# A change to a kernel

A Trainium2 kernel in raw Bass. Each change is traced through the code before it is run; then its result is given, and at the end why.

## The inputs

From the reference program:

~~~python
D_MODEL = 2048
BATCH = 1
SEQ = 512
DEPTH = 1
HEAD_DIM = 64
ATTN_GROUPS = ((128, 1), (512, 4), (2048, 16))
N_ATTN_GROUPS = len(ATTN_GROUPS)
ATTN_HEADS_PER_GROUP = 8
ATTN_HEADS = N_ATTN_GROUPS * ATTN_HEADS_PER_GROUP
ATTN_WIDTH = ATTN_HEADS * HEAD_DIM
ATTN_OUT_WIDTH = ATTN_HEADS_PER_GROUP * HEAD_DIM
ALIBI_MAX_BIAS = 8.0
RWKV_HEADS = 16
RWKV_WIDTH = RWKV_HEADS * HEAD_DIM
DECAY_LORA = 64
ICLR_LORA = 64
GATE_LORA = 160
N_DIRS = 2
N_BRANCHES = 2
RWKV_IN_WIDTH = 3 * RWKV_WIDTH + DECAY_LORA + ICLR_LORA + GATE_LORA
IN_WIDTH = 3 * ATTN_WIDTH + RWKV_IN_WIDTH + N_BRANCHES * D_MODEL
FFN_HIDDEN = -(-8 * D_MODEL // (3 * 256)) * 256
RMS_EPS = 1e-6
GN_EPS = 64e-5
L2_EPS = 1e-12
NEG_INF = -1e30
kernel_name = 'hybrid_dilated_attn_rwkv7_swiglu'
_drawn_inputs = setup_inputs
def setup_inputs(seed: int = 0) -> dict:
    key = jax.random.key(seed)
    ks = jax.random.split(key, 26)
    f32 = jnp.float32
    def nrm(k, shape, scale):
        return jax.random.normal(k, shape, f32) * scale
    L, C = DEPTH, RWKV_WIDTH
    ramp = jnp.linspace(-6.0, -1.0, C, dtype=f32)
    return {
        'x': nrm(ks[0], (BATCH, SEQ, D_MODEL), 1.0),
        'norm1_w': 1.0 + nrm(ks[1], (L, D_MODEL), 0.05),
        'w_in': nrm(ks[2], (L, D_MODEL, IN_WIDTH), D_MODEL ** -0.5),
        'b_gate': nrm(ks[3], (L, N_BRANCHES, D_MODEL), 0.1),
        'q_norm_w': 1.0 + nrm(ks[4], (L, HEAD_DIM), 0.05),
        'k_norm_w': 1.0 + nrm(ks[5], (L, HEAD_DIM), 0.05),
        'shift_mu_prev': jax.random.uniform(ks[6], (L, RWKV_IN_WIDTH), f32, 0.0, 0.5),
        'shift_mu_next': jax.random.uniform(ks[7], (L, RWKV_IN_WIDTH), f32, 0.0, 0.5),
        'decay_w0': ramp + nrm(ks[8], (L, N_DIRS, C), 0.1),
        'decay_w2': nrm(ks[9], (L, N_DIRS, DECAY_LORA, C), 0.5 * DECAY_LORA ** -0.5),
        'iclr_a0': nrm(ks[10], (L, N_DIRS, C), 0.1),
        'iclr_a2': nrm(ks[11], (L, N_DIRS, ICLR_LORA, C), 0.5 * ICLR_LORA ** -0.5),
        'gate_g2': nrm(ks[12], (L, GATE_LORA, C), GATE_LORA ** -0.5),
        'k_k': 0.85 + nrm(ks[13], (L, C), 0.05),
        'k_a': 1.0 + nrm(ks[14], (L, C), 0.05),
        'r_k': nrm(ks[15], (L, RWKV_HEADS, HEAD_DIM), 0.1),
        'ln_x_w': 1.0 + nrm(ks[16], (L, C), 0.05),
        'ln_x_b': nrm(ks[17], (L, C), 0.02),
        'w_branch_attn': nrm(ks[18], (L, ATTN_OUT_WIDTH, D_MODEL), ATTN_OUT_WIDTH ** -0.5),
        'w_branch_rwkv': nrm(ks[19], (L, C, D_MODEL), C ** -0.5),
        'w_out': nrm(ks[20], (L, D_MODEL, D_MODEL), D_MODEL ** -0.5),
        'norm2_w': 1.0 + nrm(ks[21], (L, D_MODEL), 0.05),
        'w_ffn_gate': nrm(ks[22], (L, D_MODEL, FFN_HIDDEN), D_MODEL ** -0.5),
        'w_ffn_up': nrm(ks[23], (L, D_MODEL, FFN_HIDDEN), D_MODEL ** -0.5),
        'w_ffn_down': nrm(ks[24], (L, FFN_HIDDEN, D_MODEL), FFN_HIDDEN ** -0.5),
    }
def setup_inputs(seed=0):
    import zlib
    import numpy as np
    out = dict(_drawn_inputs(seed))
    spreads = {}
    factors = {'b_gate': 4.112,
     'q_norm_w': 8.0,
     'k_norm_w': 8.0,
     'decay_w2': 4.689,
     'iclr_a0': 4.052,
     'k_k': 4.098,
     'k_a': 2.991,
     'ln_x_w': 3.573,
     'ln_x_b': 8.0}
    for name, (base, spread) in spreads.items():
        noise = np.random.default_rng([zlib.crc32(name.encode()), seed]).standard_normal(out[name].shape)
        drawn = base * np.exp(spread * noise) if base else spread * noise
        out[name] = __import__('jax').numpy.asarray(drawn.astype(out[name].dtype))
    for name, factor in factors.items():
        out[name] = (out[name] * factor).astype(out[name].dtype)
    return out
~~~

## The kernel

This version passes the check below. Parts that the changes do not touch are left out, as marked.

~~~python
from contextlib import ExitStack
import numpy as np
import concourse.bass as bass
from concourse import mybir
F32 = mybir.dt.float32
F32R = mybir.dt.float32r
ALU = mybir.AluOpType
ACT = mybir.ActivationFunctionType
AX = mybir.AxisListType
P = 128
SEQ, D_MODEL = 512, 2048
TT = SEQ // P
KD = D_MODEL // P
HEAD_DIM = 64
# ... lines 15 to 18 left out
RW = 1024
NPAIR = RW // P
# ... lines 21 to 30 left out
ROW_ATTN, ROW_RKV = 0, 3 * ATTN_WIDTH
ROW_SW = ROW_RKV + 3 * RW
ROW_IC = ROW_SW + 2 * RW
ROW_GATE = ROW_IC + 2 * RW
ROW_MIX = ROW_GATE + RW
ROW_KK = ROW_MIX + 2 * D_MODEL
ROW_BONUS = ROW_KK + RW
ROW_END = ROW_BONUS + RW
CH = 64
NCH = SEQ // CH
NQ = 4
HALF = 32
PARAMS = {}
# ... lines 44 to 51 left out
N_PARAM_A = PARAMS["w0"][0]
# ... lines 53 to 55 left out
def two_faced(nc, ctx, name, shape):
    with nc.sbuf_tensor(name + "_rounded", shape, F32R) as rounded:
        pass
    return rounded, ctx.enter_context(nc.sbuf_tensor(name + "_plain", shape, F32))
def weight_stream(nc, ctx, g, tag=""):
    g.w_raw = [ctx.enter_context(nc.sbuf_tensor(f"w_raw{s}{tag}", [P, KD, P], F32)) for s in range(2)]
    g.w_hi = [ctx.enter_context(nc.sbuf_tensor(f"w_hi{s}{tag}", [P, KD, P], F32R)) for s in range(2)]
    g.w_lo = [ctx.enter_context(nc.sbuf_tensor(f"w_lo{s}{tag}", [P, KD, P], F32R)) for s in range(2)]
    g.w_landed = [nc.alloc_semaphore(f"w_landed{s}{tag}") for s in range(2)]
    g.w_hi_ready = nc.alloc_semaphore(f"w_hi_ready{tag}")
    g.w_lo_ready = nc.alloc_semaphore(f"w_lo_ready{tag}")
    g.w_used = nc.alloc_semaphore(f"w_used{tag}")
# ... lines 68 to 72 left out
        self.slot, self.loads = c % 2, loads
    def count(self, back=0):
        return self.outer * self.outer_per + self.it * self.per + (self.c - back + 1)
    def slot_count(self, back=0):
        return (self.outer * (8 * self.outer_per) + self.it * (8 * self.per)
                + 16 * ((self.c - back) // 2 + 1 + self.loads))
def load_slab(sp, g, n, parts):
    if n.c >= 2:
        sp.wait_ge(g.w_lo_ready, n.count(2))
    at = 0
    for i, (k, view) in enumerate(parts):
        ins = sp.dma_start(g.w_raw[n.slot][:, at:at + k, :], view)
# ... lines 85 to 98 left out
    ins = None
# ... lines 100 to 103 left out
        ins = pe.matmul(bank, wh, hi[:, ka, :], start=False, stop=stop and j == len(ks) - 1)
    return ins
def param(g, name, i=0, n=1):
    at = PARAMS[name][0] + i
# ... lines 108 to 158 left out
def phase_setup(nc, g, a, xt):
    with ExitStack() as ctx:
        sb = lambda n, s, d=F32: ctx.enter_context(nc.sbuf_tensor(n, s, d))
# ... lines 162 to 179 left out
        zeroed, const_ready, ssq_ready, ms_ready = sem("zeroed"), sem("const_ready"), sem("ssq_ready"), sem("ms_ready")
# ... lines 181 to 186 left out
        def rows(name, src, n, lo_row=0):
            at = PARAMS[name][0] + lo_row
            t, at = (rows_a, at) if at < N_PARAM_A else (rows_b, at - N_PARAM_A)
# ... lines 190 to 193 left out
        for nm, key in (("mu_prev", "shift_mu_prev"), ("mu_next", "shift_mu_next")):
            rows(nm, a[key][:, 0:26 * P].rearrange("l (k p) -> (l k) p", p=P), 26)
            at = PARAMS[nm][0] + 26
            row_loads.append((rows_a[at:at + 1, 0:32], a[key][:, 26 * P:26 * P + 32]))
        for nm, key in (("qn", "q_norm_w"), ("kn", "k_norm_w")):
            at = PARAMS[nm][0]
# ... lines 200 to 320 left out
def phase_project(nc, g, a, zt):
# ... lines 322 to 328 left out
    with ExitStack() as ctx:
        sb = lambda n, s, d=F32: ctx.enter_context(nc.sbuf_tensor(n, s, d))
# ... lines 331 to 359 left out
        with nc.Block() as block:
# ... lines 361 to 402 left out
            def _(act):
# ... lines 404 to 437 left out
                for base, n, _, _, norms, w in SECTIONS:
                    last = base + n == SEND
# ... lines 440 to 493 left out
            def _(dve):
# ... lines 495 to 517 left out
                def norm(base, i, j, norms, w, first):
# ... lines 519 to 531 left out
                    dve.scalar_tensor_tensor(out=out[st.slot][:, :], in0=raw[st.slot][:, :], scalar=param(g, w),
                                             in1=y[:, :], op0=ALU.mult, op1=ALU.mult).then_inc(g.out_ready, 1)
                def turn(base, i, norms, w, first=False):
                    for j in range(UN):
                        st = Step(base + j, i, UN)
                        drain(st, first and j < 2)
                        if not w:
                            slot_free(st)
                            dve.wait_ge(drained, st.count() - C0)
                            dve.tensor_copy(out[st.slot][:, :], raw[st.slot][:, :]).then_inc(g.out_ready, 1)
                        elif j:
                            norm(base, i, j - 1, norms, w, first and j - 1 < 2)
# ... lines 544 to 547 left out
                for base, n, _, _, norms, w in SECTIONS:
                    skip = 1 if base == C0 else 0
                    if skip:
                        turn(base, 0, norms, w, first=True)
                    with dve.Fori(0, n // UN - skip) as i:
                        turn(base + skip * UN, i, norms + skip * UN, w)
NUNIT = 2 * 2 * NCH
AHEAD = 4
NSET = AHEAD + 1
DECAY_SCALE = float(np.exp(np.float64(-0.5)))
N_SLAB = 3 * NPAIR
EARLY_GATES = 5
NGATE = 32 - EARLY_GATES
KH = KD // 2
RAW_RING, HI_RING = 5, 4
# ... lines 563 to 578 stand in the diff
    if not 0 <= n < NUNIT:
        return False
    return name not in ("ts", "st", "state") or (n // 2) % NCH < NCH - 1
def slot_counts(stages):
    counts, c = {}, 0
    for slot in SLOTS:
        for name, which in stages:
            n = unit_at(slot, which)
# ... lines 587 to 590 left out
PE_AT, DVE_AT, ACT_AT = (slot_counts(s) for s in (PE_SLOT, DVE_SLOT, ACT_SLOT))
def phase_scan(nc, g, a, zt, yt, nb, yb):
    w_in = a["w_in"].rearrange("l (k p) n -> (l p) k n", p=P)
    with ExitStack() as ctx:
        sb = lambda n, s, d=F32: ctx.enter_context(nc.sbuf_tensor(n, s, d))
# ... lines 596 to 598 left out
        gbank = [ctx.enter_context(nc.psum_tensor(f"gbank{b}", [P, SEQ], F32)) for b in range(2)]
        r_in, k_in, kk_in, sw_in, ic_in, v_in = (sb(n, [P, NQ, CH]) for n in ("r_in", "k_in", "kk_in", "sw_in", "ic_in", "v_in"))
        cum, ex, e_inv, b0 = (sb(n, [P, NQ, CH]) for n in ("cum", "ex", "e_inv", "b0"))
        e_in, e_ex = sw_in, ex
        a_bd, b_bd, k_bd, v_bd, ak_bd = (sb(n, [P, NQ, P]) for n in ("a_bd", "b_bd", "k_bd", "v_bd", "ak_bd"))
# ... lines 604 to 615 left out
        w_lo, w_raw = two_faced(nc, ctx, "gate_w", [P, RAW_RING * KH, P])
        w_hi = sb("gate_w_hi", [P, HI_RING * KH, P], F32R)
        gate = [sb(f"gate{i}", [P, SEQ]) for i in range(2)]
        b_in, bonus = sb("b_in", [P, 5, HS]), sb("bonus", [P, HS])
        made, taken_dve, taken_act = sem("scan_made"), sem("scan_taken_dve"), sem("scan_taken_act")
        zeroed, prep_chain, prep_ready = sem("scan_zeroed"), sem("prep_chain"), sem("prep_ready")
        landed, n_stored, y_stored = sem("in_landed"), sem("n_stored"), sem("y_stored")
# ... lines 623 to 626 left out
        w_landed = [sem(f"gate_w_landed{i}") for i in range(RAW_RING)]
        hi_ready, lo_ready, w_used, gate_taken = sem("gate_hi_ready"), sem("gate_lo_ready"), sem("gate_w_used"), sem("gate_taken")
        gate_stored = [sem(f"gate_stored{i}") for i in range(2)]
        b_landed, b_chain, b_summed, b_ready, b_stored = (sem(n) for n in ("b_landed", "b_chain", "b_summed", "b_ready", "b_stored"))
        N_ZERO = 5 + 2 + 2 + 2
        def place(n):
            it, s = divmod(n, 2)
            h, i = divmod(it, NCH)
            return s, h, (i * CH if s == 0 else SEQ - CH - i * CH)
        def ordered(t, s):
# ... lines 637 to 642 stand in the diff
            return w_hi[:, (h % HI_RING) * KH:(h % HI_RING + 1) * KH, :]
        with nc.Block() as block:
            @block.gpsimd
            def _(pool):
                for t in (a_bd, b_bd, k_bd, v_bd, ak_bd, w_bd, u_bd, *d_bd):
                    pool.memset(t[:, :, :], 0.0).then_inc(zeroed, 1)
                for t in low:
                    pool.memset(t[:, :, :], 0.0).then_inc(zeroed, 1)
                for it in range(NUNIT // 2):
# ... lines 652 to 654 left out
                    done = it * 61
                    pool.memset(m[:, :, :].rearrange("p i t -> p (i t)")[:, 0:HALF * HALF:HALF + 1], 1.0).then_inc(inv_chain, 1)
                    done += 1
                    for j in range(HALF - 2, 0, -1):
# ... lines 659 to 663 left out
                        pool.wait_ge(inv_chain, done + 1)
                        pool.tensor_tensor(m[:, 0:j, j + 1:HALF], m[:, 0:j, j + 1:HALF], st, ALU.add).then_inc(inv_chain, 1)
                        done += 2
                        pool.wait_ge(inv_chain, done)
                    pool.engine_nop().then_inc(inverted, 1)
            @block.sync
            def _(sp):
                def load(n):
                    s, h, at = place(n)
                    rows = lambda base: zt[base + h * (NQ * P):base + (h + 1) * (NQ * P), at:at + CH].rearrange("(q p) c -> p q c", p=P)
                    for dst, base in ((sw_in, ROW_SW + s * RW), (kk_in, ROW_KK), (ic_in, ROW_IC + s * RW), (k_in, ROW_RKV + RW),
                                      (r_in, ROW_RKV), (v_in, ROW_RKV + 2 * RW)):
                        sp.dma_start(dst[:, :, :], rows(base)).then_inc(landed, 16)
                def weights(h):
                    if h >= RAW_RING:
                        sp.wait_ge(w_used, h - RAW_RING + 1)
# ... lines 680 to 685 stand in the diff
                load(0)
                for h in range(1, 4):
# ... lines 688 to 696 stand in the diff
                        sp.dma_start(nb[it % 4, s].rearrange("q p t -> p q t"), n_sb[:, :, :]).then_inc(n_stored, 16)
                        if s == 1:
                            sp.wait_ge(n_stored, 16 * (v + 1))
                            if it >= 2:
                                sp.wait_ge(inv_stored[it % 2], 16 * (it // 2))
                            for z in S2:
                                src = nb[it % 4, z].rearrange("q (e i) t -> (q e) i t", e=2)
                                for hb in range(2):
# ... lines 705 to 721 stand in the diff
                        sp.dma_start(yb[it % 2], blocks[it % 2][:, :, :].rearrange("p i t -> p (i t)")).then_inc(inv_stored[it % 2], 16)
                        sp.wait_ge(inv_stored[it % 2], 16 * (it // 2 + 1))
                        for s in S2:
                            n = 2 * it + s
                            if n >= 2:
                                sp.wait_ge(made, PE_AT["x3", n - 2])
                            else:
                                sp.wait_ge(zeroed, N_ZERO)
                            for hb in range(2):
                                src = yb[it % 2, 8 * (2 * hb + s):8 * (2 * hb + s) + 8, :].rearrange("(q e) (i t) -> e i q t", e=2, t=HALF)
                                for e in range(2):
                                    at = CH * e + HALF * hb
                                    sp.dma_start(d_bd[s][at:at + HALF, :, at:at + HALF], src[e]).then_inc(d_landed[s], 16)
                            for e in range(2):
# ... lines 736 to 751 stand in the diff
                    sp.wait_ge(gate_stored[i], 16 * ((NGATE - i + 1) // 2))
            @block.scalar
            def _(act):
                def compact(dst, src, sem_taken):
                    act.copy(dst[0:CH, :, :], src[0:CH, :, 0:CH])
                    act.copy(dst[CH:P, :, :], src[CH:P, :, CH:P]).then_inc(sem_taken, 1)
                def spread(dst, src, sem_taken):
# ... lines 759 to 782 stand in the diff
                        if name == "x1":
                            act.wait_ge(made, PE_AT["x1", n])
                            act.copy(x1[:, :, :], bank[0][:, :, :]).then_inc(taken_act, 1)
                        elif name == "ta":
                            act.wait_ge(made, PE_AT["ta", n])
                            compact(xar[st][:, :, CH:P], bank[4], taken_act)
                        elif name == "tb":
                            act.wait_ge(made, PE_AT["tb", n])
                            compact(rb[st][:, :, CH:P], bank[5], taken_act)
                        elif name == "wx":
                            act.wait_ge(made, PE_AT["x3", n])
# ... lines 794 to 796 left out
                        elif name == "tk":
                            act.wait_ge(made, PE_AT["tk", n])
                            compact(rk[st][:, :, CH:P], bank[1], taken_act)
                        elif name == "tv":
                            act.wait_ge(made, PE_AT["tv", n])
                            act.copy(v_t[st][:, :, :], bank[4][:, :, :]).then_inc(taken_act, 1)
                        elif name == "exps":
                            act.wait_ge(taken_dve, DVE_AT["decays", n])
                            act.activation(g_end[n % (NSET + 1)][:, :], by_scan(cum, s)[:, :, CH - 1], ACT.Exp, scale=-DECAY_SCALE)
# ... lines 806 to 811 stand in the diff
                        elif name == "y":
                            act.wait_ge(made, PE_AT["yh", n])
                            if n >= 1:
                                act.wait_ge(y_stored, 16 * n)
# ... lines 816 to 822 stand in the diff
                strict = g.order[:, 0:1, :].broadcast_to([P, NQ, CH])
# ... lines 824 to 831 stand in the diff
                    ins = dve.tensor_tensor(raw_half(w_lo, h)[:, r, :], raw_half(w_raw, h)[:, r, :], hi_half(h)[:, r, :].bitcast(F32), ALU.subtract)
                    if q == 1:
                        ins.then_inc(lo_ready, 1)
                def bonus_terms(b):
                    def par(name):
                        return param(g, name, b // 2)
                    dve.wait_ge(b_landed, 80 * (b + 1))
                    dve.tensor_tensor(b_in[:, 3, :], b_in[:, 3, :], b_in[:, 4, :], ALU.add).then_inc(b_chain, 1)
                    dve.wait_ge(b_chain, 4 * b + 1)
                    dve.tensor_scalar(b_in[:, 3, :], b_in[:, 3, :], -2.0, par("k_a"), ALU.add, ALU.mult).then_inc(b_chain, 1)
                    dve.wait_ge(b_chain, 4 * b + 2)
                    dve.scalar_tensor_tensor(out=b_in[:, 3, :], in0=b_in[:, 3, :], scalar=2.0, in1=b_in[:, 1, :],
                                             op0=ALU.add, op1=ALU.mult).then_inc(b_chain, 1)
                    dve.wait_ge(b_chain, 4 * b + 3)
                    dve.scalar_tensor_tensor(out=b_in[:, 0, :], in0=b_in[:, 0, :], scalar=par("r_k"), in1=b_in[:, 3, :],
                                             op0=ALU.mult, op1=ALU.mult).then_inc(b_chain, 1)
                def bonus_out(b):
# ... lines 849 to 867 stand in the diff
                        h = n // (2 * NCH)
                        if name == "ab":
                            dve.wait_ge(made, PE_AT["ab", n])
# ... lines 871 to 874 left out
                        elif name == "xadd":
                            dve.wait_ge(made, PE_AT["lx", n])
                            dve.tensor_tensor(xar[st][:, :, 0:P], xar[st][:, :, 0:P], bank[2][:, :, :], ALU.add).then_inc(taken_dve, 1)
                        elif name == "ak":
                            dve.wait_ge(made, PE_AT["ak", n])
                            for e in range(2):
                                r = slice(CH * e, CH * e + CH)
                                dve.tensor_tensor(ak_bd[r, :, r], bank[3][r, :, 0:CH], strict[r], ALU.mult)
                            dve.tensor_tensor(rk[st][:, :, 0:CH], bank[3][:, :, CH:P], within, ALU.mult).then_inc(taken_dve, 1)
                        elif name == "decays":
                            links = 4 * n
                            dve.wait_ge(landed, 96 * (n + 1))
# ... lines 887 to 898 left out
                        elif name == "qg":
                            dve.wait_ge(made, PE_AT["qg", n])
                            dve.tensor_tensor(qg[:, :, 0:CH], xar[st][:, :, P:3 * CH], bank[2][:, :, 0:CH], ALU.add)
                            dve.tensor_tensor(qg[:, :, CH:P], eyes, bank[2][:, :, CH:P], ALU.add).then_inc(taken_dve, 1)
                        elif name == "operands":
                            dve.wait_ge(taken_act, ACT_AT["exps", n])
                            dve.wait_ge(prep_chain, 4 * n + 4)
                            if n >= 1:
                                dve.wait_ge(made, PE_AT["tv", n - 1])
# ... lines 908 to 910 left out
                            dve.scalar_tensor_tensor(out=t[:, :, CH:P], in0=ordered(kk_in, s), scalar=-1.0, in1=by_scan(e_ex, s),
                                                     op0=ALU.mult, op1=ALU.mult).then_inc(prep_ready, 1)
                            dve.tensor_tensor(t[:, :, P:3 * CH], ordered(r_in, s), by_scan(e_in, s), ALU.mult)
                            for e in range(2):
# ... lines 915 to 921 stand in the diff
                                ins = dve.tensor_copy(a_bd[r, :, r], t[r, :, CH:P])
                            ins.then_inc(taken_dve, 1)
                        elif name == "state":
# ... lines 925 to 945 stand in the diff
                    pe.matmul(o, wl, g.h_hi[:, k, :], start=k == 0, stop=False)
                    pe.matmul(o, wh, g.h_lo[:, k, :], start=False, stop=False)
                    ins = pe.matmul(o, wh, g.h_hi[:, k, :], start=False, stop=k == KD - 1)
                    if kk == KH - 1:
                        ins.then_inc(w_used, 1)
                def stage(name, n, s, st):
                    if name == "x1":
                        pe.wait_ge(d_landed[s], 96 * (n // 2 + 1))
                        pe.wait_ge(taken_act, ACT_AT["akv", n])
                        if n >= 1:
                            pe.wait_ge(taken_act, ACT_AT["st" if has_stage("st", n - 1) else "y", n - 1])
                        for q in Q:
                            ins = pe.matmul(bank[0][:, q, :], d_bd[s][:, q, :], xar[st][:, q, 0:P], start=True, stop=True)
                    elif name == "ab":
                        pe.wait_ge(taken_dve, DVE_AT["operands", n])
                        if n >= 1:
                            pe.wait_ge(taken_act, ACT_AT["tk", n - 1])
                        for q in Q:
                            ins = pe.matmul(bank[1][:, q, :], b_bd[:, q, :], xar[st][:, q, CH:3 * CH], start=True, stop=True)
                    elif name == "lx":
                        pe.wait_ge(taken_act, ACT_AT["x1", n])
# ... lines 967 to 970 left out
                    elif name == "ak":
                        if n >= 1:
                            pe.wait_ge(taken_act, ACT_AT["akv", n - 1])
# ... lines 974 to 979 left out
                    elif name == "ta":
                        if n >= 1:
                            pe.wait_ge(taken_act, ACT_AT["tv", n - 1])
                        for q in Q:
                            ins = pe.transpose(bank[4][:, q, :], a_bd[:, q, :], g.ident[:, :])
                    elif name == "tb":
                        before = [x for x in (n - AHEAD - 1, n - AHEAD - 2) if has_stage("state", x)]
                        if n >= 1:
                            pe.wait_ge(taken_act, ACT_AT["tb", n - 1])
# ... lines 989 to 992 left out
                    elif name == "qg":
                        pe.wait_ge(taken_act, ACT_AT["wx", n])
                        for q in Q:
                            ins = pe.matmul(bank[2][:, q, :], w_bd[:, q, :], rb[st][:, q, :], start=True, stop=True)
                    elif name == "tk":
                        pe.wait_ge(taken_dve, DVE_AT["ab", n])
# ... lines 999 to 1005 stand in the diff
                        first = (n // 2) % NCH == 0
                        pe.wait_ge(taken_act, ACT_AT["ux", n])
                        pe.wait_ge(taken_dve, DVE_AT["qg", n])
                        if not first:
                            pe.wait_ge(taken_dve, DVE_AT["state", n - 2])
                        for q in Q:
                            o = bank[0][:, q, :]
                            pe.matmul(o, v_t[st][:, q, :], rk[st][:, q, :], start=True, stop=False)
                            ins = pe.matmul(o, u_bd[:, q, :], rb[st][:, q, :], start=False, stop=first)
                            if not first:
                                ins = pe.matmul(o, state[s][:, q, :], qg[:, q, :], start=False, stop=True)
                    elif name == "akv":
                        pe.wait_ge(taken_dve, DVE_AT["ak", n])
                        pe.wait_ge(taken_act, ACT_AT["tv", n])
                        for q in Q:
                            ins = pe.matmul(bank[3][:, q, :], ak_bd[:, q, :], v_t[st][:, q, :], start=True, stop=True)
                    elif name == "ts":
                        pe.wait_ge(taken_act, ACT_AT["st", n])
                        if has_stage("tb", n + AHEAD):
                            pe.wait_ge(taken_act, ACT_AT["tb", n + AHEAD])
                        elif n >= 1 and has_stage("state", n - 1):
                            pe.wait_ge(taken_dve, DVE_AT["state", n - 1])
# ... lines 1028 to 1048 stand in the diff
    eng_wait(dve.tensor_tensor(t, t, s, ALU.mult))
    eng_wait(dve.tensor_scalar(t, t, -0.5, 1.5, ALU.mult, ALU.add))
def windows(t):
# ... lines 1052 to 1054 left out
ATT_PER_PAIR = 6
N_ATT = (ATTN_HPG // 2) * ATT_PER_PAIR
N_SLOT = N_SLAB + EARLY_GATES
RING = 5
N_BC = 12
def att_unit(n):
    j, u = divmod(n, ATT_PER_PAIR)
# ... lines 1062 to 1064 left out
def att_pe(s):
    first = [("open", s, 4 if s == 0 else 0)]
    if is_key(s - 2):
        first.append(("heads", s - 2, 0))
    if s < N_ATT:
        first.append(("scores", s, 3))
    if 0 <= s - 1 < N_ATT:
        if (s - 1) % ATT_PER_PAIR == 0:
            j = (s - 1) // ATT_PER_PAIR
            first += [("turn_v0", j, 2), ("turn_v12", j, 2)]
        first += [("turn_p", s - 1, 5), ("sum", s - 1, 0)]
    if s == N_SLAB + 1:
        first += [("turn_rows", gr, 2) for gr in range(3)]
    if s == N_SLAB + 3:
        first += [("spread", n, 2) for n in range(8)]
# ... lines 1080 to 1126 left out
        for st in stages(s):
# ... lines 1128 to 1131 left out
def phase_attention(nc, g, a, zt, oat):
    w_in = a["w_in"].rearrange("l (k p) n -> (l p) k n", p=P)
    NP = ATTN_HPG // 2
    H = ATTN_HPG
    NH = 2 * N_SLOT
    with ExitStack() as ctx:
        sb = lambda n, s, d=F32: ctx.enter_context(nc.sbuf_tensor(n, s, d))
# ... lines 1139 to 1148 left out
        w_lo, w_raw = two_faced(nc, ctx, "slab_w", [P, RING * KH, P])
# ... lines 1150 to 1159 left out
        m_row, d_row, m_top, total = spare[0:3], spare[3:6], spare[6], spare[7]
# ... lines 1161 to 1165 left out
        made, taken_dve, taken_act, chain = sem("att_made"), sem("att_taken_dve"), sem("att_taken_act"), sem("att_chain")
        qk_landed = [sem(f"qk_landed{i}") for i in range(3)]
        v_landed = sem("v_landed")
        w_landed = [sem(f"slab_w_landed{i}") for i in range(RING)]
        hi_ready, lo_ready, w_used = sem("slab_hi_ready"), sem("slab_lo_ready"), sem("slab_w_used")
# ... lines 1171 to 1176 left out
        def raw_half(t, h):
            return t[:, (h % RING) * KH:(h % RING + 1) * KH, :]
        def hi_half(h):
            return w_hi[:, (h % (RING - 1)) * KH:(h % (RING - 1) + 1) * KH, :]
# ... lines 1181 to 1187 left out
        with nc.Block() as block:
            @block.sync
            def _(sp):
                def weights(h):
                    if h >= NH:
                        return
                    if h >= RING:
                        sp.wait_ge(w_used, h - RING + 1)
                    col, k = slab_rows(h // 2)[0], (h % 2) * KH
                    sp.dma_start(raw_half(w_raw, h), w_in[:, k:k + KH, col:col + P]).then_inc(w_landed[h % RING], 16)
                def load(dst, base, gr, j, signal):
                    row = ROW_ATTN + base + gr * H * HEAD_DIM + j * P
# ... lines 1200 to 1214 left out
                for s in range(N_SLOT + 2):
                    weights(2 * s + 4)
                    j, at = divmod(s, ATT_PER_PAIR)
# ... lines 1218 to 1231 left out
                    if 0 <= s - 1 < N_SLOT:
                        x, row = s - 1, slab_rows(s - 1)[1]
                        sp.wait_ge(taken_dve, freed(x))
                        sp.dma_start(zt[row:row + P, :], out[x % 2][:, :]).then_inc(out_stored[x % 2], 16)
                    if is_key(s - 2):
                        row = ROW_KK + ((s - 2) // 3) * P
# ... lines 1238 to 1252 left out
            def _(act):
                def high(h):
                    if h < NH:
                        act.wait_ge(w_landed[h % RING], 16 * (h // RING + 1))
                        if h >= RING - 1:
                            act.wait_ge(w_used, h - RING + 2)
                        act.copy(hi_half(h), raw_half(w_raw, h)).then_inc(hi_ready, 1)
# ... lines 1260 to 1498 left out
def phase_output(nc, g, a, zt, yt, xt, oat, out):
# ... lines 1500 to 1510 left out
    with ExitStack() as ctx:
# ... lines 1512 to 1519 left out
        NP = NPAIR
        wkv, y_back, bonus, gate = (g.act_plain[:, k * NP:(k + 1) * NP, :] for k in range(4))
# ... lines 1522 to 1963 left out
def build(nc, a, out):
    g = Shared()
    with ExitStack() as ctx:
        zt = nc.dram_tensor("zt", [ROW_END, SEQ], F32, kind="Internal").ap()
# ... lines 1968 to 1971 left out
        sb = lambda n, s, d=F32: ctx.enter_context(nc.sbuf_tensor(n, s, d))
        g.ident = sb("ident", [P, P])
        g.head_ones = sb("head_ones", [P, P])
# ... lines 1975 to 2023 left out
~~~

## The check

Each version is built for the chip and then run in the instruction-level simulator with its race detector on. The run must end, and the outputs must be finite and agree with the reference within bounds. A version can fail by a data race, a semaphore race, a deadlock, NaN or inf, wrong values, a read of memory that it has not written, or a refusal by the build. The simulator fills memory that was never written with NaN and refuses most reads of bytes that still belong to an earlier tile.

## Change 1, to the kernel above

~~~diff
--- before.py
+++ after.py
@@ -563,16 +563,38 @@
 HS = SEQ // 2
 PE_SLOT = (("x1", "u"), ("ab", "v"), ("lx", "u"), ("ak", "v"), ("x3", "u"), ("ta", "v"), ("tb", "v"), ("qg", "u"),
            ("tk", "v"), ("tv", "v"), ("yh", "u"), ("akv", "v"), ("ts", "u"))
-GATE_TILES = {"ab": 2, "ak": 2, "tb": 3, "tv": 2, "akv": 3, "ts": 4}
+GATE_SHARE = {"ab": 2, "ak": 2, "tb": 3, "tv": 2, "akv": 3, "ts": 4}
 DVE_SLOT = (("ab", "v"), ("xadd", "u"), ("ak", "v"), ("decays", "w"), ("qg", "u"), ("operands", "w"), ("state", "u"))
 ACT_SLOT = (("x1", "u"), ("ta", "v"), ("tb", "v"), ("wx", "u"), ("ux", "u"), ("tk", "v"), ("tv", "v"),
-            ("exps", "w"), ("akv", "v"), ("y", "u"), ("st", "u"))
+            ("exps", "w"), ("vbd", "w"), ("akv", "v"), ("y", "u"), ("st", "u"))
 SLOTS = range(-AHEAD - 1, NUNIT)
-def slab_in(slot):
-    return slot + AHEAD + 1
-def bonus_in(g, back):
-    b, even = divmod(g - back - 1, 2)
-    return b if not even and 0 <= b < 2 * NPAIR else None
+def tiles_before(slot):
+    first, last, total = AHEAD + 1, NUNIT - AHEAD, KD * NGATE
+    k = slot + first
+    if k <= first:
+        return KD * max(k, 0)
+    ends = 13 * AHEAD
+    if slot <= last:
+        return KD * first + (total - KD * first - ends) * slot // last
+    return min(total - ends + 13 * (slot - last), total)
+def tiles_after(slot, name):
+    names = list(GATE_SHARE)
+    share = sum(GATE_SHARE[x] for x in names[:names.index(name) + 1])
+    return tiles_before(slot) + (tiles_before(slot + 1) - tiles_before(slot)) * share // KD
+def next_halves(slot):
+    return [h for h in range(2 * NGATE) if tiles_before(slot + 1) <= KH * h < tiles_before(slot + 2)]
+def slab_end(slot):
+    c, done = divmod(tiles_before(slot), KD)
+    return c, KD - done
+SOON = 7
+def slab_done(slot):
+    c, left = slab_end(slot)
+    if c >= NGATE or left > tiles_before(slot + 1) - tiles_before(slot):
+        return None, False
+    return c, left < SOON
+def bonus_in(slot):
+    b, odd = divmod(slot + AHEAD - 1, 2)
+    return b if not odd and 0 <= b < 2 * NPAIR else None
 def unit_at(slot, which):
     return slot + {"u": 0, "v": AHEAD, "w": AHEAD + 1}[which]
 def has_stage(name, n):
@@ -637,6 +659,11 @@
             return t[:, :, ::-1] if s else t[:, :, :]
         def by_scan(t, s):
             return t[:, ::-1, :] if s else t[:, :, :]
+        def bonus_slot(b):
+            return 2 * b - AHEAD + 1
+        def bonus_bank(slot):
+            c, left = slab_end(slot)
+            return gbank[c % 2 if left < SOON else (c + 1) % 2]
         def raw_half(t, h):
             return t[:, (h % RAW_RING) * KH:(h % RAW_RING + 1) * KH, :]
         def hi_half(h):
@@ -680,6 +707,11 @@
                     c, k = h // 2, (h % 2) * KH
                     sp.dma_start(raw_half(w_raw, h), w_in[:, k:k + KH, COL_GATES + (c + EARLY_GATES) * P:COL_GATES + (c + EARLY_GATES + 1) * P]
                                  ).then_inc(w_landed[h % RAW_RING], 16)
+                def store_gate(c):
+                    if c is not None:
+                        row = ROW_MIX + (c + EARLY_GATES) * P
+                        sp.wait_ge(gate_taken, c + 1)
+                        sp.dma_start(zt[row:row + P, :], gate[c % 2][:, :]).then_inc(gate_stored[c % 2], 16)
                 def bonus_rows(b, row):
                     return zt[row + (b // 2) * P:row + (b // 2 + 1) * P, (b % 2) * HS:(b % 2 + 1) * HS]
                 weights(0)
@@ -688,9 +720,8 @@
                     weights(h)
                 for slot in SLOTS:
                     u, v, w = (unit_at(slot, x) for x in "uvw")
-                    c = slab_in(slot)
-                    if 2 * c + 4 < 2 * NGATE:
-                        weights(2 * c + 4)
+                    for h in next_halves(slot + 1)[:1]:
+                        weights(h)
                     if 0 <= v < NUNIT:
                         it, s = divmod(v, 2)
                         sp.wait_ge(taken_dve, DVE_AT["ab", v])
@@ -705,17 +736,15 @@
                                     at = 8 * (2 * hb + z)
                                     sp.dma_start(blocks[it % 2][at:at + 8, :, :],
                                                  src[:, hb * HALF:(hb + 1) * HALF, hb * HALF:(hb + 1) * HALF]).then_inc(n_landed[it % 2], 16)
-                    b = bonus_in(c, 2)
+                    b = bonus_in(slot - 1)
                     if b is not None:
                         sp.wait_ge(b_ready, b + 1)
                         sp.dma_start(bonus_rows(b, ROW_BONUS), bonus[:, :]).then_inc(b_stored, 16)
-                    b = bonus_in(c, 0)
+                    b = bonus_in(slot + 1)
                     if b is not None:
                         for i, row in enumerate((ROW_RKV, ROW_RKV + RW, ROW_RKV + 2 * RW, ROW_IC, ROW_IC + RW)):
                             sp.dma_start(b_in[:, i, :], bonus_rows(b, row)).then_inc(b_landed, 16)
-                    if 1 <= c <= NGATE:
-                        sp.wait_ge(gate_taken, c)
-                        sp.dma_start(zt[ROW_MIX + (c + EARLY_GATES - 1) * P:ROW_MIX + (c + EARLY_GATES) * P, :], gate[(c - 1) % 2][:, :]).then_inc(gate_stored[(c - 1) % 2], 16)
+                    store_gate(slab_done(slot - 1)[0])
                     if slot % 2 and 0 <= slot + 1 < NUNIT:
                         it = (slot + 1) // 2
                         sp.wait_ge(inverted, it + 1)
@@ -736,16 +765,18 @@
                                 at = CH * e
                                 sp.dma_start(low[s][at:at + HALF, :, at + HALF:at + CH],
                                              nb[it % 4, s, :, at:at + HALF, HALF:CH].rearrange("q i t -> i q t")).then_inc(d_landed[s], 16)
-                    if 2 * c + 5 < 2 * NGATE:
-                        weights(2 * c + 5)
+                    for h in next_halves(slot + 1)[1:]:
+                        weights(h)
                     if 0 <= w < NUNIT - 1:
                         sp.wait_ge(taken_dve, DVE_AT["operands", w])
+                        sp.wait_ge(taken_act, ACT_AT["vbd", w])
                         load(w + 1)
                     if 0 <= u < NUNIT:
                         s, h, at = place(u)
                         sp.wait_ge(taken_act, ACT_AT["y", u])
                         sp.dma_start(yt[s, h * NQ * P:(h + 1) * NQ * P, at:at + CH].rearrange("(q p) c -> p q c", p=P),
                                      y_sb[:, :, :]).then_inc(y_stored, 16)
+                store_gate(slab_done(NUNIT - 1)[0])
                 sp.wait_ge(y_stored, 16 * NUNIT)
                 sp.wait_ge(b_stored, 16 * 2 * NPAIR)
                 for i in range(2):
@@ -759,24 +790,30 @@
                     act.copy(dst[0:CH, :, 0:CH], src[0:CH, :, :])
                     act.copy(dst[CH:P, :, CH:P], src[CH:P, :, :]).then_inc(sem_taken, 1)
                 def high(h):
-                    if h < 2 * NGATE:
-                        act.wait_ge(w_landed[h % RAW_RING], 16 * (h // RAW_RING + 1))
-                        if h >= HI_RING:
-                            act.wait_ge(w_used, h - HI_RING + 1)
-                        act.copy(hi_half(h), raw_half(w_raw, h)).then_inc(hi_ready, 1)
+                    act.wait_ge(w_landed[h % RAW_RING], 16 * (h // RAW_RING + 1))
+                    if h >= HI_RING:
+                        act.wait_ge(w_used, h - HI_RING + 1)
+                    act.copy(hi_half(h), raw_half(w_raw, h)).then_inc(hi_ready, 1)
+                def take_gate(c):
+                    act.wait_ge(w_used, 2 * c + 2)
+                    if c >= 2:
+                        act.wait_ge(gate_stored[c % 2], 16 * (c // 2))
+                    act.copy(gate[c % 2][:, :], gbank[c % 2][:, :]).then_inc(gate_taken, 1)
+                act.wait_ge(zeroed, N_ZERO)
                 for h in range(3):
                     high(h)
                 for slot in SLOTS:
-                    c = slab_in(slot)
-                    if 1 <= c <= NGATE:
-                        act.wait_ge(w_used, 2 * c)
-                        if c >= 3:
-                            act.wait_ge(gate_stored[(c - 1) % 2], 16 * ((c - 1) // 2))
-                        act.copy(gate[(c - 1) % 2][:, :], gbank[(c - 1) % 2][:, :]).then_inc(gate_taken, 1)
+                    c, soon = slab_done(slot - 1)
+                    if c is not None and not soon:
+                        take_gate(c)
+                    c, soon = slab_done(slot)
                     for name, which in ACT_SLOT:
                         n = unit_at(slot, which)
                         if name == "tk":
-                            high(2 * c + 3)
+                            for h in next_halves(slot)[1:]:
+                                high(h)
+                        if name == "exps" and soon:
+                            take_gate(c)
                         if not has_stage(name, n):
                             continue
                         s, st = n % 2, n % NSET
@@ -806,6 +843,14 @@
                             act.activation(e_in[:, :, :], cum[:, :, :], ACT.Exp, scale=-DECAY_SCALE)
                             act.activation(e_ex[:, :, :], ex[:, :, :], ACT.Exp, scale=-DECAY_SCALE)
                             act.activation(e_inv[:, :, :], cum[:, :, :], ACT.Exp, scale=DECAY_SCALE).then_inc(taken_act, 1)
+                        elif name == "vbd":
+                            act.wait_ge(landed, 96 * (n + 1))
+                            if n >= 1:
+                                act.wait_ge(made, PE_AT["tv", n - 1])
+                            for e in range(2):
+                                r = slice(CH * e, CH * e + CH)
+                                ins = act.copy(v_bd[r, :, r], ordered(v_in, s)[r])
+                            ins.then_inc(taken_act, 1)
                         elif name == "akv":
                             act.wait_ge(made, PE_AT["akv", n])
                             compact(xar[st][:, :, 0:CH], bank[3], taken_act)
@@ -816,7 +861,11 @@
                             act.copy(ordered(y_sb, s), bank[0][:, :, 0:CH]).then_inc(taken_act, 1)
                         elif name == "st":
                             spread(w_bd, bank[0][:, :, CH:P], taken_act)
-                    high(2 * c + 4)
+                    for h in next_halves(slot + 1)[:1]:
+                        high(h)
+                c, soon = slab_done(NUNIT - 1)
+                if c is not None and not soon:
+                    take_gate(c)
             @block.vector
             def _(dve):
                 dve.wait_ge(zeroed, N_ZERO)
@@ -824,8 +873,6 @@
                 within = g.order[:, 1:2, :].broadcast_to([P, NQ, CH])
                 eyes = g.eyes[:, :].unsqueeze(1).broadcast_to([P, NQ, CH])
                 def low_part(h, q):
-                    if h >= 2 * NGATE:
-                        return
                     if q == 0:
                         dve.wait_ge(hi_ready, h + 1)
                     r = slice(q * (KH // 2), (q + 1) * (KH // 2))
@@ -849,19 +896,25 @@
                     dve.wait_ge(b_summed, b + 1)
                     if b >= 1:
                         dve.wait_ge(b_stored, 16 * b)
-                    dve.tensor_tensor(bonus[:, :], b_in[:, 2, :], gbank[1][:, 0:HS], ALU.mult).then_inc(b_ready, 1)
+                    dve.tensor_tensor(bonus[:, :], b_in[:, 2, :], bonus_bank(bonus_slot(b))[:, 0:HS], ALU.mult).then_inc(b_ready, 1)
                 for h in range(2):
                     for q in range(2):
                         low_part(h, q)
                 for slot in SLOTS:
-                    c = slab_in(slot)
-                    low_part(2 * c + 2, 0)
+                    first, second = next_halves(slot)[:1], next_halves(slot)[1:]
+                    b = bonus_in(slot)
+                    for h in first:
+                        low_part(h, 0)
                     for name, which in DVE_SLOT:
                         n = unit_at(slot, which)
                         if name == "xadd":
-                            low_part(2 * c + 2, 1)
+                            for h in first:
+                                low_part(h, 1)
                         if name == "state":
-                            low_part(2 * c + 3, 0)
+                            for h in second:
+                                low_part(h, 0)
+                        if name == "decays" and b is not None and slab_end(slot)[1] >= SOON:
+                            bonus_out(b)
                         if not has_stage(name, n):
                             continue
                         s, st = n % 2, n % NSET
@@ -915,7 +968,6 @@
                                 r = slice(CH * e, CH * e + CH)
                                 dve.tensor_tensor(b_bd[r, :, r], ordered(b0, s)[r], by_scan(e_inv, s)[r], ALU.mult)
                                 dve.tensor_tensor(k_bd[r, :, r], ordered(k_in, s)[r], by_scan(e_inv, s)[r], ALU.mult)
-                                dve.tensor_copy(v_bd[r, :, r], ordered(v_in, s)[r])
                             dve.wait_ge(prep_ready, n + 1)
                             for e in range(2):
                                 r = slice(CH * e, CH * e + CH)
@@ -925,21 +977,23 @@
                             dve.wait_ge(made, PE_AT["ts", n])
                             ge = g_end[n % (NSET + 1)][:, :].unsqueeze(2).broadcast_to([P, NQ, P])
                             dve.tensor_tensor(state[s][:, :, :], bank[5][:, :, :], ge, ALU.mult).then_inc(taken_dve, 1)
-                    low_part(2 * c + 3, 1)
-                    if bonus_in(c, 0) is not None:
-                        bonus_terms(bonus_in(c, 0))
-                    if bonus_in(c, 1) is not None:
-                        bonus_out(bonus_in(c, 1))
+                    for h in second:
+                        low_part(h, 1)
+                    if b is not None and slab_end(slot)[1] < SOON:
+                        bonus_out(b)
+                    if bonus_in(slot + 1) is not None:
+                        bonus_terms(bonus_in(slot + 1))
             @block.tensor
             def _(pe):
                 Q = range(NQ)
-                def gate_tile(c, k):
+                def gate_tile(i, bonuses):
+                    c, k = divmod(i, KD)
                     h, kk = 2 * c + k // KH, k % KH
                     if k == 0:
                         if c >= 2:
                             pe.wait_ge(gate_taken, c - 1)
-                            if c % 2:
-                                pe.wait_ge(b_ready, (c - 1) // 2)
+                        if bonuses:
+                            pe.wait_ge(b_ready, bonuses)
                     if kk == 0:
                         pe.wait_ge(lo_ready, h + 1)
                     wh, wl, o = hi_half(h)[:, kk, :], raw_half(w_lo, h)[:, kk, :], gbank[c % 2][:, :]
@@ -999,7 +1053,7 @@
                         for q in Q:
                             ins = pe.transpose(bank[1][:, q, :], k_bd[:, q, :], g.ident[:, :])
                     elif name == "tv":
-                        pe.wait_ge(taken_act, ACT_AT["ta", n])
+                        pe.wait_ge(taken_act, max(ACT_AT["ta", n], ACT_AT["vbd", n]))
                         for q in Q:
                             ins = pe.transpose(bank[4][:, q, :], v_bd[:, q, :], g.ident[:, :])
                     elif name == "yh":
@@ -1028,21 +1082,28 @@
                         for q in Q:
                             ins = pe.transpose(bank[5][:, q, :], w_bd[:, q, :], g.ident[:, :])
                     ins.then_inc(made, 1)
+                bonuses = 0
+                def sum_bonus(b, slot, taken):
+                    pe.wait_ge(b_chain, 4 * b + 4)
+                    pe.wait_ge(gate_taken, min(taken, NGATE))
+                    pe.matmul(bonus_bank(slot)[:, 0:HS], g.head_ones[:, :], b_in[:, 0, :], start=True, stop=True).then_inc(b_summed, 1)
                 for slot in SLOTS:
-                    c, k = slab_in(slot), 0
+                    at, b = tiles_before(slot), bonus_in(slot)
+                    c, left = slab_end(slot)
                     for name, which in PE_SLOT:
                         n = unit_at(slot, which)
                         if has_stage(name, n):
                             stage(name, n, n % 2, n % NSET)
-                        if c < NGATE:
-                            for k in range(k, k + GATE_TILES.get(name, 0)):
-                                gate_tile(c, k)
-                            k += 1 if name in GATE_TILES else 0
-                        b = bonus_in(c, 1)
-                        if name == "akv" and b is not None:
-                            pe.wait_ge(b_chain, 4 * b + 4)
-                            pe.wait_ge(gate_taken, min(c, NGATE))
-                            pe.matmul(gbank[1][:, 0:HS], g.head_ones[:, :], b_in[:, 0, :], start=True, stop=True).then_inc(b_summed, 1)
+                        if name == "akv" and b is not None and left < SOON:
+                            sum_bonus(b, slot, c + 1)
+                            bonuses = b + 1
+                        if name in GATE_SHARE:
+                            for at in range(at, tiles_after(slot, name)):
+                                gate_tile(at, bonuses)
+                            at = tiles_after(slot, name)
+                        if name == "ab" and b is not None and left >= SOON:
+                            sum_bonus(b, slot, c)
+                            bonuses = b + 1
 def rsqrt_newton(eng_wait, dve, y, t, s):
     eng_wait(dve.reciprocal(y, y))
     eng_wait(dve.tensor_tensor(t, y, y, ALU.mult))
~~~

### Trace

1. Hunks in order.
- Tables: `GATE_TILES` becomes `GATE_SHARE`; "vbd" joins `ACT_SLOT`; `tiles_before`, `tiles_after`, `next_halves`, `slab_end`, `slab_done` and the new `bonus_in` appear.
- `bonus_slot`/`bonus_bank`: the bonus sum may use either `gbank`.
- SP: `store_gate`, weights by `next_halves`, bonus DMAs re-indexed, `load(w + 1)` also waits for "vbd", a last `store_gate`.
- ACT: `take_gate`, wait on `zeroed`, "vbd" writing `v_bd`, highs by `next_halves`.
- DVE: low parts by `next_halves`, `bonus_out` at two places, the `v_bd` copy removed.
- PE: `gate_tile(i, bonuses)`, "tv" wait, `sum_bonus`.

2. Tile schedule. NUNIT 32, so slots run -5..31; total = 16·27 = 432. T(-5..0) = 0,16,32,48,64,80. For slots 0..28, T = 80 + 300·slot//28: T(1)=90, T(2)=101, T(3)=112, T(4)=122, T(14)=230, T(27)=369, T(28)=380. Then 393, 406, 419, and T(32)=432, where `min` holds it. The shares sum to 16, so "ts" closes at T(slot+1). Their key order matches `PE_SLOT`. Every tile 0..431 is issued once, in order.

3. Half coverage. Halves starting in slots -5 and -4 are h = 0..3, which SP preloads; slot -5 then loads `next_halves(-4)`, the halves of slot -3: 4 and 5. A slot of 10 to 16 tiles contains one or two multiples of 8, so `[:1]` and `[1:]` cover all. ACT does 0,1,2, then 3 at "tk", then 4 at the end of slot -5. DVE does 0,1, then 2,3. Counts `h + 1` stay sequential. At slot 30 DVE handles h=53 (tile 424); slot 31 has none, so dropping the `h < 2 * NGATE` guards is covered by the range itself.

4. Could the weight waits deadlock? `weights(h)` needs tile 8h-32 reached, `high(h)` tile 8h-24.
- Slot -1: h=12 (96) needs 64 = T(-1); its high at slot end needs 72, inside slot -1.
- Slot 26: h=49 (392) needs 360, two tiles into slot 26 (T=358), issued mid-slot by SP.
- Slot 29: h=53 needs 392, below T(29)=393; its high at slot end needs 400, inside slot 29.
- Highs at "tk": slot 27, h=49 needs 368 ≤ 369; slot 29, h=52 needs 392 ≤ 393; slot -1, h=11 needs 64.
All are met by PE work that does not depend on the waiter.

5. Does every slab get taken and stored once? A slab ends in a slot if `left` ≤ that slot's tiles, and after 10 to 13 tiles no second slab can end. Slot 1: T mod 16 = 10, left 6, done, soon. Slot 2: 101 mod 16 = 5, left 11, 11 tiles, done, not soon. Slot 3: left 16, none. Slot 28: 380 mod 16 = 12, left 4, soon. Slot 29: left 7, not soon. Slot 30: left 10, 13 tiles, done. Slot 31: left 13, 13 tiles, done, taken after the loop by `slab_done(NUNIT - 1)` and stored by the last `store_gate`. Slot -6 gives 16 > 0, none. Final waits 16·14 and 16·13 match 14 even and 13 odd slabs.

6. Soon case: ACT waits `w_used` 2c+2 before "exps", so PE must finish the slab without "exps" of this slot. Tiles issued through "tv" are D·9//16: 6 for D=11, 5 for D=10, 7 for D=13. In bonus slots `sum_bonus` sits at "akv" before the "akv" tiles and waits for `gate_taken` c+1, so left > D·9//16 would deadlock there. Odd slots with left < 7: slot 1 left 6, D=11 (6 ≤ 6); slot 7 left 5, D=10 (5 ≤ 5); slots 13, 19, 25 left 5, D=11. Even slots: 4 (left 6, D=11), 10, 16, 22 (left 5), 28 (left 4, D=13). Each slab is finished by the tiles after "tv", and ACT needs only PE's "tv" to reach that copy. No cycle.

7. Other bonus slots: sum after the "ab" tiles, waits `gate_taken` c. Slot -3: c=2, bank 1; slab 1 ended in slot -4 and ACT takes it at the start of slot -3. Slot 5: T=133, c=8, left 11, bank 1; slab 7 must be taken. Slab 7 ended at tile 128, in slot 4 (left 6, soon), so it was taken there. DVE's `bonus_out` before "decays" needs that sum and, for b ≥ 1, the store of the previous bonus.

8. Bank reuse. `gate_tile` at k == 0 waits `gate_taken` c-1 and `b_ready` for the latest `bonuses`, so neither ACT's read nor DVE's bonus read of that bank is overtaken. With left < 7 the bonus goes to bank c%2 after slab c is taken, while c+1 uses the other bank. `bonus_bank(bonus_slot(b))` uses slot 2b-3, the slot where `bonus_in` gives b, so PE and DVE agree. PE, ACT and DVE never meet in one bank unsynchronised; the Trainium skill's PSUM page makes such a meeting an error.

9. `b_in` and `bonus`: SP loads b at slot 2b-4, after waiting `b_ready` for b-1 in the same slot and storing it. `bonus_out(b)` waits `b_stored` 16·b. The next sum waits `b_chain`, which follows that load. Ordered.

10. Gate buffers: `take_gate` waits `gate_stored[c % 2]` 16·(c//2), meaning all earlier stores of that parity, and one store per parity is in flight, so the DMA count cannot be met by a mixture.

11. "vbd": `v_bd` zeros come from pool; ACT waits `zeroed` N_ZERO = 11 (7 + 2 + 2 memsets). It waits `landed` 96·(n+1) and `made` for "tv" of n-1, which is issued in the same slot and needs only ACT's earlier "ta" plus "vbd" of the preceding slot. SP cannot reload `v_in` before `ACT_AT["vbd", w]`. "tv" waits the larger of "ta" and "vbd". One increment on the second copy suffices, since the skill calls ScalarE strict FIFO. Each fp32 copy keeps matching 64-partition ranges; reversed free-dim views already appear in ACT's `y` copy.

12. Removed DVE copy: its `tv` n-1 wait stays, still guarding `k_bd`. `a_bd`, `b_bd`, `k_bd` are untouched. ACT counts come from `slot_counts(ACT_SLOT)`, so the extra increment shifts all waits; the lines inside that function are left out. Names: in DVE `h` is reassigned by `h = n // (2 * NCH)` before its stage use; PE's `at`, `c` are local to the loop.

13. Forecast: no fault found. The riskiest access is the bonus sum into the bank just vacated by slab c; `pe.wait_ge(gate_taken, min(taken, NGATE))` closes it, with `b_ready` at the next slab start, and the left/share numbers of step 6 keep it free of deadlock, at equality in slots 1 and 7. A pass is expected.

Verdict before the run: it passes the check (chance of passing: 88 in 100).

### Result

The version deadlocked.

~~~text
DeadlockException: Deadlock detected!
simulate(): machine quiescent with 27 timeline(s) still parked — deadlock:
  core 0 I-11044: parked on SemWait { wait: SyncWait { sync_type: semaphore, id: 100, ant_name: Some("scan_made"), wait_mode: sem_ge_imm, wait_value: Some(54), wait_reg: None }, receive_overhead_ns: 7 }
  core 0 I-12855: parked on SemWait { wait: SyncWait { sync_type: semaphore, id: 131, ant_name: Some("b_ready"), wait_mode: sem_ge_imm, wait_value: Some(3), wait_reg: None }, receive_overhead_ns: 12 }
  core 0 I-6798: parked on SemWait { wait: SyncWait { sync_type: semaphore, id: 110, ant_name: Some("n_landed1"), wait_mode: sem_ge_imm, wait_value: Some(128), wait_reg: None }, receive_overhead_ns: 35 }
[cut]
~~~

## Trying a fix

The message, cut after three timelines, shows waits for `scan_made` 54 and `b_ready` 3. PE issues 28 stages in slots -4 to -1 and 13 in slot 0, so 54 is "ts" in slot 1, awaited by DVE's "state". There T = 90 and `left` is 6. At "akv" the added line `bonuses = b + 1` makes 3, and the "akv" tiles, 96 and 97, open slab 6, which waits `b_ready` 3 before "ts" is issued. DVE raises that only in `bonus_out(2)`, after "state": a cycle. Slot 7 (`left` 5, tile 160) repeats it. SP's wait for 3 in slot 2 likely starves `n_landed1`. Slab c+1 uses the other bank, so the new count is needed only from slab c+2 on. Raising it at slot end cures both slots without moving DVE past left-out "operands" lines.

~~~diff
--- before.py
+++ after.py
@@ -1097,5 +1097,4 @@
                         if name == "akv" and b is not None and left < SOON:
                             sum_bonus(b, slot, c + 1)
-                            bonuses = b + 1
                         if name in GATE_SHARE:
                             for at in range(at, tiles_after(slot, name)):
@@ -1105,4 +1104,6 @@
                             sum_bonus(b, slot, c)
                             bonuses = b + 1
+                    if b is not None:
+                        bonuses = b + 1
 def rsqrt_newton(eng_wait, dve, y, t, s):
     eng_wait(dve.reciprocal(y, y))
~~~

PE now issues "ts" in slots 1 and 7 without the current bonus, so DVE can finish "state" and raise `b_ready`. Slab c+2, the next writer of the bonus bank, cannot start in the same slot and still waits for the new count; slab c+1 still waits for the preceding bonus. Slots with `left` of at least 7 keep their immediate update. The remaining risk is a later cycle or a left-out wait that this early stop hid. A pass is likely. Chance of passing: 85 in 100.

The patched version passed the check.

The pass confirms that nothing else stops this run; the patched version was not run on a chip. The patch cures the fault: PE no longer waits in slots 1 and 7 for an increment that follows "ts". It adds no order and gives up no part of the change. Slabs after such a slot still wait for the new count.

One sentence of the try is wrong: in slot 2 SP does not reach its wait for `b_ready` 3. It stops earlier in that slot, at `sp.wait_ge(taken_dve, DVE_AT["ab", v])`, because DVE is still in "state" of slot 1. That wait keeps `n_landed1` from growing, and the `b_ready` 3 in the message is PE's wait.

## Why change 1 failed

The rule comes from the code: PE runs its stream in order, so a wait in `gate_tile` must not need an increment that DVE makes only after a stage PE issues later. Only a slab that reuses the bonus's bank needs that increment.

Before the change the sum always went to `gbank[1]`, each slot ran at most one slab, and the slab of a bonus slot was an even one in `gbank[0]`. Only odd slabs waited for `b_ready`, and the next one opened in the following slot, after "ts". The change lets a slab open in the middle of a slot, behind the sum, and makes every new slab wait for the newest bonus, whichever bank that bonus used.

A chip would hang too: the Trainium skill's page on debugging hangs lists unsatisfiable semaphore waits as a hang cause.

The trace in hindsight. Step 6 ends "No cycle" after testing only ACT's copy of the finished slab. It counted tiles through "tv" and noted equality in slots 1 and 7, but never asked what the "akv" tiles are: the first tile of the next slab, issued straight after `sum_bonus`.

Step 8 read the `b_ready` wait only as protection against overtaking, assuming that the increment could arrive. The printed `if b is not None and slab_end(slot)[1] < SOON` at the end of the DVE slot shows that it cannot arrive before "ts". Step 7 traced `bonus_out` only for its early place. Step 13 then called the bonus sum free of deadlock on step 6's numbers.

Slots 13, 19 and 25 escape: six tiles through "tv" against left 5 open the next slab before the sum. The patched version gives slots 1 and 7 the same kind of `b_ready` wait, since the new count is not yet in force when their next slab opens.

To carry over. When a change moves a wait, or the increment that answers it, within a slot, follow each wait that guards buffer reuse back to its producer, and check that the producer does not sit behind a stage that the waiting engine issues later. A guard shared by two banks should be checked for waits on the bank that is not being reused.
